# A change to a kernel

A Trainium2 kernel in raw Bass. Each change is traced through the code before it is run; then its result is given, and at the end why.

## The inputs

From the reference program:

~~~python
D_MODEL = 1024
BATCH = 1
SEQ = 512
DEPTH = 1
HEAD_DIM = 64
ATT_SLOTS = 8
DIL_PATTERNS = ((128, 1), (512, 4), (2048, 16))
N_DIL = 3
ATT_SUBHEADS = ATT_SLOTS * N_DIL
ATT_BLOCK = 128
ATT_Q = ATT_SUBHEADS * HEAD_DIM
ATT_KV = ATT_SLOTS * HEAD_DIM
ALIBI_MAX_EXP = 8.0
CONV_CH = 512
CONV_K = 31
MLSTM_HEADS = 4
MLSTM_DH = 128
MLSTM_W = MLSTM_HEADS * MLSTM_DH
MLSTM_CONV_K = 4
MLSTM_CHUNK = 128
N_BRANCH = 3
N_GROUPS_MOE = 4
EXPERTS_PER_GROUP = 8
N_EXPERTS = N_GROUPS_MOE * EXPERTS_PER_GROUP
TOP_K = 2
D_EXPERT = 256
MOE_BLOCK = 128
PLE_DIM = 256
EPS = 1e-6
SPLITS = (ATT_Q, ATT_KV, ATT_KV, 2 * CONV_CH, MLSTM_W, MLSTM_W, MLSTM_W, MLSTM_W,
          MLSTM_HEADS, MLSTM_HEADS, N_BRANCH * D_MODEL)
D_IN = sum(SPLITS)
SPLIT_IDX = tuple(int(c) for c in np.cumsum(SPLITS)[:-1])
kernel_name = "hybrid_dilated_conv_mlstm_hmoe"
~~~

The reference program's inputs, by name, type and shape:

~~~text
x: float32 [1, 512, 1024]
p: float32 [1, 1, 512, 256]
g_mix: float32 [1, 1024]
w_in: float32 [1, 1024, 8712]
conv_w: float32 [1, 31, 512]
conv_b: float32 [1, 512]
conv_ln_g: float32 [1, 512]
conv_ln_b: float32 [1, 512]
mlstm_conv_w: float32 [1, 4, 1024]
mlstm_conv_b: float32 [1, 1024]
mlstm_i_bias: float32 [1, 4]
mlstm_f_bias: float32 [1, 4]
w_br_att: float32 [1, 512, 1024]
w_br_conv: float32 [1, 512, 1024]
w_br_mlstm: float32 [1, 512, 1024]
w_out: float32 [1, 1024, 1024]
g_ffn: float32 [1, 1024]
w_router_g: float32 [1, 1024, 4]
b_router_g: float32 [1, 4]
w_router_e: float32 [1, 1024, 32]
b_router_e: float32 [1, 32]
w_exp_gate: float32 [1, 32, 1024, 256]
w_exp_up: float32 [1, 32, 1024, 256]
w_exp_down: float32 [1, 32, 256, 1024]
g_ple: float32 [1, 1024]
w_ple_gate: float32 [1, 1024, 1024]
w_ple_proj: float32 [1, 256, 1024]
g_final: float32 [1024]
~~~

## The kernel

This version passes the check below. Parts that the changes do not touch are left out, as marked.

~~~python
from contextlib import ExitStack
import numpy as np
import concourse.bass as bass
from concourse import mybir
F32 = mybir.dt.float32
F32R = mybir.dt.float32r
I32 = mybir.dt.int32
ALU = mybir.AluOpType
ACT = mybir.ActivationFunctionType
AXX = mybir.AxisListType.X
P = 128
D = 1024
SEQ = 512
T = SEQ // P
KD = D // P
# ... lines 16 to 19 left out
ROUNDS = 4
CH = 512
CONV_K = 31
MCONV_K = 4
DH = 128
NGROUP, PER_GROUP = 4, 8
NEXP = NGROUP * PER_GROUP
# ... lines 27 to 39 left out
RING = 7
ROWS = 4
# ... lines 42 to 52 left out
G_MIX, G_FFN, G_PLE, CONV_W, CONV_B, LN_G, LN_B, MCONV, EPS_COL, IF_BIAS, NCHAN = (
# ... lines 54 to 57 left out
        at, n = _C[name]
# ... lines 59 to 86 left out
def build(nc, x, consts, chan, g_mix, r_bias, g_final, w_cm, w_tm, w_if, w_gate, w_branch, w_out,
# ... lines 88 to 91 left out
    with ExitStack() as ctx:
# ... lines 93 to 102 left out
        chn = sb("chn", [P, NCHAN])
        yT = sb("yT", [P, 3, ROUNDS, SEQ])
        arena = sb("arena", [P, 128 * 256])
        def parts_in(name, tensor, shape, skip=0):
            return nc.alloc_sbuf_tensor_at(name, shape, F32R, offset=offset_of[tensor] + 4 * skip)
# ... lines 108 to 115 left out
        banks = [ctx.enter_context(nc.psum_tensor(f"bank{i}", [P, 512], F32)) for i in range(8)]
        PA, PB, S_1, S_4, S_16, TR, OUT, MM = banks
# ... lines 118 to 121 left out
        class Place:
            def __init__(self, kib, memory=arena):
                self.at = int(kib * 256)
                self.memory = memory
            def take(self, *shape):
                n = int(np.prod(shape))
                piece = self.memory[:, self.at:self.at + n]
                self.at += n
                assert self.at <= 128 * 256
                names = "abc"[:len(shape)]
                if len(shape) > 1:
                    piece = piece.rearrange(f"p ({' '.join(names)}) -> p {' '.join(names)}",
                                            **dict(zip(names, shape)))
                return piece
        pl = Place(0)
# ... lines 137 to 151 left out
        pl = Place(76)
# ... lines 153 to 160 left out
        ym = pl.take(T, P)
        sgo = pl.take(T, P)
        assert pl.at + KD * P <= 128 * 256
        cm_high_b = parts_in("cm_high_b", "arena", [P, KD * P], -(-pl.at // 8) * 8)[:, :]
        rows = Place(20).take(5, SEQ)
        xn = Place(4).take(T, D)
        gmix_row = Place(33).take(D)
        if_sum, forget, forget_log = (Place(10 + 2 * i).take(SEQ) for i in range(3))
        w_if_low = Place(64).take(KD, 36)
        wg = [Place(48).take(3, KD * P), Place(66).take(3, KD * P)]
        wb = [Place(60).take(3, 4 * P), Place(78).take(3, 4 * P)]
        wo = Place(88).take(2, KD, 512)
        lnt = Place(66).take(ROUNDS, SEQ)
        sgl = Place(92).take(ROUNDS, SEQ)
        pl = Place(112)
        rst = pl.take(SEQ)
        lnr = pl.take(SEQ)
# ... lines 178 to 184 stand in the diff
        down_w = [Place(32).take(2048), yflat[:, 4096:6144]] + [Place(at).take(2048) for at in (40, 112, 104)]\
            + [x_flat[:, 0:2 * D], x_flat[:, 2 * D:4 * D]]
# ... lines 187 to 198 stand in the diff
        wtm_high = x_parts[:, 0:3 * D].rearrange("p (k c) -> p k c", k=KD)
        w_if_high = x_parts[:, 0:KD * 36].rearrange("p (k c) -> p k c", k=KD)
        w_if_low_parts = Place(16, low_parts).take(KD, 36)
        cm_high = [cm_high_b, x_parts[:, 3 * D:4 * D]]
        gate_high = [x_parts[:, br * D:(br + 1) * D] for br in range(3)]
        wcm_low = Place(0, low_parts).take(4, KD * P)
        wtm_low = Place(16, low_parts).take(KD, 3 * P)
        wg_low = [Place(at, low_parts).take(3, KD * P) for at in (0, 18)]
        wb_low = [Place(at, low_parts).take(3, 4 * P) for at in (12, 30)]
        y_high = [Place(at, y_parts).take(ROUNDS, SEQ) for at in (14, 0, 22)]
        wb_high = [x_parts[:, 3 * D:3 * D + 512], x_parts[:, 3 * D + 512:4 * D], Place(30, y_parts).take(4 * P)]
# ... lines 210 to 217 stand in the diff
        wo_high = [parts_in(f"wo_high{half}", "arena", [P, KD, 512], at * 256)[:, :, :] for half, at in enumerate((48, 64))]
        wo_low = parts_in("wo_low", "arena", [P, 2, KD, 512], 88 * 256)
# ... lines 220 to 228 stand in the diff
        xr = [mflat[:, b * 512:(b + 1) * 512] for b in range(ROWS)]
        yr = [mflat[:, (ROWS + b) * 512:(ROWS + b + 1) * 512] for b in range(ROWS)]
        x2_halves = x2_rows.rearrange("s (h c) -> (s h) c", h=2)
        expert_halves = expert_rows.rearrange("s (h c) -> (s h) c", h=2)
        GU, HT, Y, HIT, HIT_WEIGHT, OVER_HIT = (MM, S_1), S_4, (OUT, S_16), PA, S_16, PB
        RANKS, LAST_RANKS, TOTALS = PA[:, 0:2 * NEXP], S_4[:, 0:2 * NEXP], MM[:, 64:64 + NEXP]
# ... lines 235 to 308 left out
        rounded = sem("rounded")
        h_rounded = sem("h_rounded")
# ... lines 311 to 313 left out
        gate_split = sem("gate_split")
# ... lines 315 to 374 left out
        pw_loaded = sem("pw_loaded")
        ple_mm = sem("ple_mm")
        ple_copied = [sem("ple_first_half_copied"), sem("ple_second_half_copied")]
        up_loaded = [sem(f"up_loaded{b}") for b in range(RING)]
# ... lines 379 to 383 left out
        up_done = sem("up_done")
        gate_sig = sem("gate_sig")
        gate_mul = sem("gate_mul")
        h_swished = sem("h_swished")
        h_turned = sem("h_turned")
        hx_ready = sem("hx_ready")
        down_done = sem("down_done")
        y_scaled = sem("y_scaled")
        rows_scattered = [sem(f"rows_scattered{b}") for b in range(ROWS)]
        ov_w = sem("ov_w")
# ... lines 394 to 396 left out
        pg_loaded = [sem("pg_first_loaded"), sem("pg_second_loaded")]
# ... lines 398 to 401 left out
        h3_split = sem("h3_split")
# ... lines 403 to 415 left out
        WO_ROUNDED = ROUNDS * (CM_ORDER + 1) + 3 * KD
        MERGED_ROUNDED, WO_REST_ROUNDED, PG_ROUNDED = (WO_ROUNDED + q * KD for q in (1, 2, 3))
        WO_SPLIT, MERGED_SPLIT, WO_REST_SPLIT, PG_SPLIT = (3 * KD + q * KD for q in range(4))
# ... lines 419 to 422 left out
        def _(sp):
            sp.dma_start(chn[:, :], chan).then_inc(chan_loaded, 16)
# ... lines 425 to 456 left out
            def gate_weights(slot, dt):
                sp.dma_start(wg[slot], w_gate[dt, :, :, :]).then_inc(mw_loaded[slot], 16)
            def branch_weights(slot, dt):
                sp.dma_start(wb[slot], w_branch[dt, :, :, :]).then_inc(bw_loaded[slot], 16)
            def merge_weights(slot, dt):
                gate_weights(slot, dt)
                branch_weights(slot, dt)
            sp.wait_ge(cm_done, CM_CREDIT + ROUNDS * CM_ORDER)
            gate_weights(0, 0)
            sp.wait_ge(tm_done, ROUNDS * T)
            branch_weights(0, 0)
# ... lines 468 to 474 stand in the diff
                    sp.dma_start(up_w[n % RING][:, part], w_expert[n, :, part]).then_inc(up_loaded[n % RING], 16)
            def down_weights(n):
                sp.dma_start(down_w[n % DOWN_RING], w_expert[n, :, 4096:6144]).then_inc(down_loaded[n % DOWN_RING], 16)
# ... lines 478 to 487 left out
            down_weights(RING)
# ... lines 489 to 515 left out
            sp.wait_ge(x2_squared, 2 * T)
            sp.wait_ge(x2_turned, 2 * T + 1)
            down_weights(6)
            for n in range(RING, NEXP):
# ... lines 520 to 526 stand in the diff
                    down_weights(n - 1)
            sp.wait_ge(down_done, NEXP - DOWN_RING)
            down_weights(NEXP - 1)
# ... lines 530 to 542 stand in the diff
                sp.wait_ge(rows_scattered[b], SCATTERED)
            with sp.If(n_over > 0):
                with sp.Fori(0, MAX_OVER) as j:
                    with sp.If(j < n_over):
# ... lines 547 to 561 stand in the diff
                                 expert_rows[k * SEQ + t * P:k * SEQ + (t + 1) * P, :]).then_inc(rows_loaded[t], 16)
                if t == 1:
                    sp.dma_start(gfin_sb, g_final.partition_broadcast(P)).then_inc(params_loaded, 16)
            for t in range(T - 1):
# ... lines 566 to 570 left out
            sp.dma_start(out[(T - 1) * P:T * P, 512:D], x_sb[:, T - 1, 512:D]).then_inc(stored, 16)
            sp.wait_ge(stored, (T + 1) * 16)
        @block.scalar
        def _(act):
            roots = [0]
            def root(dst, total, squared, count):
                roots[0] += 1
                act.wait_ge(squared, count)
                act.activation(dst, total, ACT.Sqrt, scale=1.0 / D, bias=chn[:, EPS_COL:EPS_COL + 1]).then_inc(rooted, 1)
# ... lines 580 to 590 left out
            def round_cm(r, n):
                act.wait_ge(matrix_then_down_loaded[n % 4], (2 * r + n // 4 + 1) * 16)
                act.wait_ge(cm_done, CM_CREDIT + r * CM_ORDER + n - 1)
                act.activation(cm_high[n % 2], wcm[:, n % 4, :], ACT.Copy).then_inc(rounded, 1)
            def round_gate(s, br):
                act.activation(gate_high[br], wg[s][:, br, :], ACT.Copy).then_inc(rounded, 1)
            def h_rounding(t):
                for half in range(2):
                    act.wait_ge(x_turned, 2 * t + half + 1)
                    act.activation(h_high[:, 4 * half:4 * half + 4, t * P:(t + 1) * P],
                                   turn_banks[t][half][:, :].rearrange("p (k s) -> p k s", k=4), ACT.Copy).then_inc(h_rounded, 1)
# ... lines 602 to 606 left out
            act.activation(w_if_high, w_if_low, ACT.Copy).then_inc(w_if_rounded, 1)
# ... lines 608 to 611 left out
            def forget_gate():
                act.wait_ge(if_projected, 1)
                act.activation(forget[0:4, :], MM[32:36, :], ACT.Identity, bias=chn[32:36, IF_BIAS:IF_BIAS + 1]).then_inc(act_step, 1)
# ... lines 615 to 617 left out
                act.activation(forget_log[0:4, :], forget_log[0:4, :], ACT.Exp, scale=-1.0).then_inc(act_step, 1)
                act.wait_ge(act_step, 3)
                act.activation(forget_log[0:4, :], forget_log[0:4, :], ACT.Ln, bias=1.0).then_inc(act_step, 1)
            def bound_exponent():
                act.wait_ge(prefix_ready, 7)
                act.activation(rows[0:4, 4, :], rows[0:4, 3, :], ACT.Exp, scale=-1.0).then_inc(act_step, 1)
            def tile_out(r, n):
                act.wait_ge(cm_done, CM_CREDIT + r * CM_ORDER + n + 1)
                dst, scale = {0: (raw[:, 0, MCONV_K - 1:], 1.0), 1: (raw[:, 1, MCONV_K - 1:], 1.0),
# ... lines 627 to 631 left out
                act.activation(dst, (PA, PB)[n % 2][:, :], ACT.Copy, scale=scale).then_inc(bank_read[n % 2], 1)
            def gate_out(r):
                act.wait_ge(cm_done, CM_CREDIT + r * CM_ORDER + 3)
                act.activation(sgt, PA[:, :], ACT.Copy).then_inc(bank_read[0], 1)
# ... lines 636 to 638 left out
            def round_tm(r):
                act.wait_ge(tm_loaded, (r + 1) * 16)
                act.activation(wtm_high, wtm, ACT.Copy).then_inc(rounded, 1)
            def probs_copy(r, u):
                n = (u % 4 + 1) * P
                act.wait_ge(probs_turned, r * 8 + u + 1)
                act.activation(pT_sb[:, u % 2, 0:n], TR[:, 0:n], ACT.Copy).then_inc(pt_ready, 1)
            def outputs_copy(r, branch):
                if branch == MEMORY:
                    act.wait_ge(ym_turned, r + 1)
                    act.activation(yT[:, 0, r, :], MM[:, :], ACT.Copy).then_inc(y_ready, 1)
                else:
                    act.wait_ge(att_turned, r + 1)
                    act.activation(yT[:, 1, r, :], TR[:, :], ACT.Copy).then_inc(y_ready, 1)
# ... lines 653 to 673 left out
            def memory_weights(r, j):
                at, width = M_AT[j], (T - j) * P
                act.wait_ge(mbd_ready, r + 1)
                act.activation(wm[:, at:at + P], mbd[:, j * P:(j + 1) * P], ACT.Exp,
                               bias=ucol[:, j, r:r + 1], scale=-1.0).then_inc(m_weights, 1)
                if j < T - 1:
                    act.activation(wm[:, at + P:at + width], mb[:, r, (j + 1) * P:], ACT.Exp,
                                   bias=ucol[:, j, r:r + 1], scale=-1.0).then_inc(m_weights, 1)
            def token_out(r, u):
                act.wait_ge(tm_done, r * T + u + 1)
                act.activation(tmv[:, u, 0:3 * P], (PA, PB)[u % 2][:, 0:3 * P], ACT.Copy).then_inc(bank_read[u % 2], 1)
# ... lines 685 to 706 left out
            def round_branch(dt, br):
                if dt:
                    act.wait_ge(branch_done, 3 * (dt - 1) + br + 1)
                act.activation(wb_high[br], wb[dt % 2][:, br, :], ACT.Copy).then_inc(branch_rounded, 1)
            def last_units(r):
                token_out(r, 0)
                for u in range(8):
# ... lines 714 to 722 left out
                    if u == 6:
# ... lines 724 to 726 left out
                        act.activation(lnr, lnr, ACT.Exp, scale=-0.5).then_inc(ln_root, 1)
                    if u == 7:
                        out_gate()
                    if u == 5:
                        act.wait_ge(y_ready, FREE + 2 * r)
                        act.activation(y_high[0][:, 0:r, :], yT[:, 0, 0:r, :], ACT.Copy).then_inc(y_rounded, 1)
# ... lines 733 to 738 left out
                    if u == 4:
                        for c in range(ROUNDS):
                            act.wait_ge(ln_step, c + 1)
                            act.activation(lnt[:, c], yT[:, 2, c, :], ACT.Square).then_inc(ln_act, 1)
                probs_copy(r, 7)
                act.activation(y_high[1][:, 0:r, :], yT[:, 1, 0:r, :], ACT.Copy).then_inc(y_rounded, 1)
                def conv_gate(c):
                    act.wait_ge(ln_step, 6 + c)
                    act.activation(sgl[:, c], yT[:, 2, c, :], ACT.Sigmoid, scale=chn[:, LN_G + c:LN_G + c + 1],
                                   bias=chn[:, LN_B + c:LN_B + c + 1]).then_inc(ln_act, 1)
# ... lines 749 to 752 left out
                act.activation(y_high[0][:, r, :], yT[:, 0, r, :], ACT.Copy).then_inc(y_rounded, 1)
# ... lines 754 to 757 left out
                act.activation(y_high[1][:, r, :], yT[:, 1, r, :], ACT.Copy).then_inc(y_rounded, 1)
# ... lines 759 to 776 left out
            def conv_rounded(c):
                act.wait_ge(yconv_ready, c + 1)
                act.activation(y_high[2][:, c, :], yT[:, 2, c, :], ACT.Copy).then_inc(y_rounded, 1)
            def wo_rounding(half, first, end):
                for k in range(first, end):
                    act.activation(wo_high[half][:, k, :], wo[:, half, k, :], ACT.Copy).then_inc(rounded, 1)
            def merged_rounding(dt):
                act.wait_ge(merged, FREE + dt + 1)
                act.activation(merged_high[:, dt, :], merged_T[:, dt, :], ACT.Copy).then_inc(rounded, 1)
            for dt in range(KD):
                for br in range(3):
# ... lines 788 to 793 left out
                    act.activation(sgm[:, br], (PA, PB, S_16)[br][:, :], ACT.Sigmoid).then_inc(gate_read, 1)
# ... lines 795 to 814 left out
            for i in range(2 * T):
# ... lines 816 to 821 left out
                if i >= T:
                    act.wait_ge(x2_squared, i + 1)
                    act.wait_ge(mean_ready, 1)
                    act.activation(rr2[:, t:t + 1], ss2[:, t:t + 1], ACT.Sqrt, scale=1.0 / D,
# ... lines 826 to 830 left out
            def gate_sigmoid(n, b2):
                act.wait_ge(up_done, n + 1)
                act.activation(sgx[b2], GU[b2][:, 0:P], ACT.Sigmoid, scale=table_w(1, n)).then_inc(gate_sig, 1)
            def hidden_copy(n, b2):
                act.wait_ge(h_turned, n + 1)
                act.activation(hx[b2], HT[:, 0:P].rearrange("p (j s) -> p j s", j=2), ACT.Copy).then_inc(hx_ready, 1)
            def scale_rows(n, b2, slot, scattered):
                act.wait_ge(down_done, n + 1)
                if scattered is not None:
# ... lines 840 to 851 stand in the diff
                if n < NEXP:
                    gate_sigmoid(n, n % 2)
# ... lines 854 to 871 stand in the diff
                with act.Fori(0, MAX_OVER) as j:
                    with act.If(j < n_over):
                        gate_sigmoid(NEXP + j, 0)
                        hidden_copy(NEXP + j, 0)
                        scale_rows(NEXP + j, 0, 0, SCATTERED + j * 16)
            def h3_rounding(t):
                for half in range(2):
                    act.wait_ge(x3_turned, 2 * t + half + 1)
                    act.activation(h_high[:, 4 * half:4 * half + 4, t * P:(t + 1) * P],
                                   (S_16, OUT)[half][:, :].rearrange("p (k s) -> p k s", k=4), ACT.Copy).then_inc(h_rounded, 1)
# ... lines 882 to 887 stand in the diff
                act.activation(junk3, x_sb[:, t, :], ACT.Square, accum_out=ss3[:, t:t + 1]).then_inc(x3_squared, 1)
            root(rr3, ss3, x3_squared, T)
            act.wait_ge(tail_rstd, 1)
            for t in range(T - 1):
                if t == T - 2:
                    h3_rounding(T - 1)
                for half in range(2):
# ... lines 895 to 897 left out
                    act.activation(sg6[:, t % 2, half * 512:(half + 1) * 512],
                                   (PA, PB, S_1, S_4)[(2 * t + half) % 4][:, :],
                                   ACT.Sigmoid, scale=rr3[:, t:t + 1]).then_inc(pg_sig, 1)
# ... lines 901 to 905 left out
            for piece, cols in enumerate(LAST_COLUMNS):
# ... lines 907 to 909 left out
                act.activation(sg6[:, 1, cols], (S_1, S_4, PA)[piece][:, 0:cols.stop - cols.start],
                               ACT.Sigmoid, scale=rr3[:, T - 1:T]).then_inc(pg_sig, 1)
# ... lines 912 to 916 left out
            act.activation(x_sb[:, T - 1, 0:512], ple_rows[T - 1][:, 0:512], ACT.Copy, scale=rr4[:, T - 1:T]).then_inc(x4_ready, 1)
        @block.tensor
        def _(pe):
            def mm(out, lhsT, rhs, start=True, stop=True):
                return pe.matmul(out, lhsT, rhs, start=start, stop=stop)
# ... lines 922 to 936 left out
            def first_column_tile():
                pe.wait_ge(rounded, 1)
                pe.wait_ge(h_split, 1)
                for k in range(KD):
                    pe.wait_ge(h_rounded, 2 * T - 1 + k // 4)
# ... lines 942 to 962 left out
            def column_tile(r, n):
                pe.wait_ge(cm_split, r * CM_ORDER + n + 1)
                pe.wait_ge(bank_read[n % 2], FREE + 6 * r + n // 2)
                for k in range(KD):
                    part = slice(k * P, (k + 1) * P)
# ... lines 968 to 970 left out
            def token_tile(r, u):
# ... lines 972 to 974 left out
                for k in range(KD):
                    part = slice(u * P, (u + 1) * P)
# ... lines 977 to 1006 left out
            def memory_scores(r, j):
# ... lines 1008 to 1012 left out
                mm(MM[:, 0:(T - j) * P], qk[:, 1, j * P:(j + 1) * P], qk[:, 0, j * P:]).then_inc(m_scores, 1)
# ... lines 1014 to 1017 left out
            def merge_gate(dt, br, first=0, end=KD):
                s = dt % 2
                pe.wait_ge(gate_split, 3 * dt + br + 1)
                if dt:
                    pe.wait_ge(gate_read, 3 * (dt - 1) + br + 1)
                for k in range(first, end):
                    part = slice(k * P, (k + 1) * P)
# ... lines 1025 to 1028 left out
            def merge_branch(dt, br):
# ... lines 1030 to 1035 left out
                for k in range(4):
                    part = slice(k * P, (k + 1) * P)
# ... lines 1038 to 1074 left out
            def memory_out(r):
                pe.wait_ge(negmax_ready, r * 8 + 8)
                pe.wait_ge(m_weighted, (r + 1) * T)
                for i in range(T):
                    bank, at = (S_1, S_4)[i // 2], (i % 2) * (DH + 1)
# ... lines 1080 to 1132 left out
            def project(i, first=0, end=3 * KD):
                half, tokens = i // T, slice(i % T * P, (i % T + 1) * P)
                bank = (PA, PB, S_1, S_4)[i % 4]
                if i >= T and first == 0:
                    pe.wait_ge(x2_ready, i - 3)
                if i == T:
                    pe.wait_ge(rounded, WO_REST_ROUNDED + KD)
                for n, (part, k) in list(enumerate(last_tile_last if i == 0 else by_part))[first:end]:
                    if i == 0 and part == 0:
                        pe.wait_ge(rounded, MERGED_ROUNDED + k + 1)
                    if i == 0 and part == 1 and k in (0, KD - 1):
                        pe.wait_ge(gate_split, WO_SPLIT + KD)
                    if i == 0 and part == 2:
                        pe.wait_ge(gate_split, MERGED_SPLIT + k + 1)
                    if i == T and n == KD:
                        pe.wait_ge(gate_split, WO_REST_SPLIT + KD)
# ... lines 1149 to 1191 left out
            for i in range(T + 1, 2 * T):
# ... lines 1193 to 1196 left out
                else:
# ... lines 1198 to 1200 left out
                    mm(RANKS[:, NEXP:], ones, tmp[:, 0, :], False, True).then_inc(routing_mm, 1)
# ... lines 1202 to 1230 left out
            mm(LAST_RANKS, const("upper"), tmp[:, 2:T, :], False, True).then_inc(routing_mm, 1)
# ... lines 1232 to 1255 left out
            def up(n, b2, w, gu_free, between=None):
                pe.wait_ge(xT_ready, n + 1)
                gu_free()
                for k in range(KD):
                    if k == KD // 2 and between:
                        between()
                    for side in range(2):
                        last = mm(GU[b2][side * BLK:(side + 1) * BLK, 0:2 * P], xT[b2][:, k % 4, k // 4, :],
                                  w[:, k * 512 + side * 2 * P:k * 512 + (side + 1) * 2 * P], k == 0, k == KD - 1)
                last.then_inc(up_done, 1)
            def turn_hidden(n, b2):
                pe.wait_ge(h_swished, n + 1)
                pe.transpose(HT[:, 0:P], hs[b2], ident).then_inc(h_turned, 1)
            def down(n, b2, w, y_free):
                pe.wait_ge(hx_ready, n + 1)
                y_free()
                for j in range(2):
                    for side in range(2):
                        at = j * 1024 + side * 512
                        last = mm(Y[b2][side * BLK:(side + 1) * BLK, :], hx[b2][:, j, :], w[:, at:at + 512], j == 0, j == 1)
                last.then_inc(down_done, 1)
            def nothing():
                pass
            turn_block(0, 0, rows_gathered[0], 16, first=True)
# ... lines 1280 to 1312 stand in the diff
                        turn_block(NEXP + j, 0, ov_gathered, (j + 1) * 16)
# ... lines 1314 to 1326 stand in the diff
                        pe.wait_ge(pg_sig, n - 3)
                    elif n < 2:
                        pe.wait_ge(ple_copied[n], T)
                    bank, tokens = (PA, PB, S_1, S_4)[n % 4], slice(t * P, (t + 1) * P)
# ... lines 1331 to 1349 stand in the diff
                        turn_rows(t + 1, x3_ready, t + 3, x3_turned, h3_split)
            pe.wait_ge(pg_sig, 5)
            for at, bank in ((0, S_4), (256, PA)):
# ... lines 1353 to 1360 stand in the diff
        def _(dve):
            steps = [0]
            def chain(ins):
                steps[0] += 1
# ... lines 1365 to 1372 left out
            def h_out(t, banks2, turned, gain, ready_sem):
                for half in range(2):
                    dve.wait_ge(turned, 2 * t + half + 1)
                    dve.tensor_tensor(hT[:, 4 * half:4 * half + 4, t * P:(t + 1) * P],
                                      banks2[half][:, :].rearrange("p (k s) -> p k s", k=4),
                                      chn[:, gain + 4 * half:gain + 4 * half + 4].unsqueeze(2).to_broadcast([P, 4, P]),
                                      ALU.mult).then_inc(ready_sem, 1)
            rooted_seen = [0]
            def rstd(root, total, done=None, offset=EPS):
# ... lines 1382 to 1384 left out
                dve.tensor_scalar(total, total, 1.0 / D, offset, ALU.mult, ALU.add).then_inc(dve_step, 1)
# ... lines 1386 to 1401 left out
            def h_remainder(t):
                for half in range(2):
                    dve.wait_ge(h_rounded, 2 * t + half + 1)
                    part = (slice(None), slice(4 * half, 4 * half + 4), slice(t * P, (t + 1) * P))
                    dve.tensor_tensor(h_low[part], turn_banks[t][half][:, :].rearrange("p (k s) -> p k s", k=4),
                                      h_high[part].bitcast(F32), ALU.subtract).then_inc(h_split, 1)
# ... lines 1408 to 1415 left out
            def low_part(high, low, weights, rounded_before, done):
                dve.wait_ge(rounded, rounded_before + 1)
                dve.tensor_tensor(low, weights, high.bitcast(F32), ALU.subtract).then_inc(done, 1)
# ... lines 1419 to 1430 left out
            dve.tensor_tensor(w_if_low_parts, w_if_low, w_if_high.bitcast(F32), ALU.subtract).then_inc(w_if_split, 1)
# ... lines 1432 to 1434 left out
            dve.tensor_scalar(if_sum[0:4, :], MM[0:4, :], chn[0:4, IF_BIAS:IF_BIAS + 1], None, ALU.add).then_inc(prefix_ready, 1)
# ... lines 1436 to 1441 left out
            dve.tensor_tensor(rows[0:4, 1, :], if_sum[0:4, :], rows[0:4, 3, :], ALU.subtract).then_inc(prefix_ready, 1)
# ... lines 1443 to 1451 left out
            def conv_steps(r, first, end):
                for j in range(first, end):
# ... lines 1454 to 1463 left out
                    if j == CONV_K - 1:
                        dve.wait_ge(conv_step, (r + 1) * CONV_K)
                        dve.tensor_tensor(yT[:, 2, r, :], cacc[:, 0], cacc[:, 1], ALU.add).then_inc(conv_ready, 1)
            def gated_input(r):
                dve.wait_ge(gate_open, r + 1)
                dve.wait_ge(cm_done, CM_CREDIT + r * CM_ORDER + 4)
                dve.tensor_tensor(ypad[:, CONV_K - 1:], PB[:, :], sgt, ALU.mult).then_inc(bank_read[1], 1)
# ... lines 1471 to 1565 left out
            def branch_low(dt, br):
                dve.wait_ge(branch_rounded, 3 * dt + br + 1)
                dve.tensor_tensor(wb_low[dt % 2][:, br, :], wb[dt % 2][:, br, :], wb_high[br].bitcast(F32),
                                  ALU.subtract).then_inc(branch_split, 1)
# ... lines 1570 to 1623 left out
            for c in range(ROUNDS):
                dve.wait_ge(y_rounded, 5 + c)
                dve.tensor_tensor(y_low[:, 2, c, :], yT[:, 2, c, :], y_high[2][:, c, :].bitcast(F32),
                                  ALU.subtract).then_inc(y_split, 1)
# ... lines 1628 to 1635 left out
            def wo_remainder(half, first, end):
                for k in range(first, end):
                    dve.wait_ge(rounded, (WO_ROUNDED, WO_REST_ROUNDED)[half] + k + 1)
                    dve.tensor_tensor(wo_low[:, half, k, :], wo[:, half, k, :], wo_high[half][:, k, :].bitcast(F32),
                                      ALU.subtract).then_inc(gate_split, 1)
            def merged_remainder(dt):
                dve.wait_ge(rounded, MERGED_ROUNDED + dt + 1)
                dve.tensor_tensor(merged_low[:, dt, :], merged_T[:, dt, :], merged_high[:, dt, :].bitcast(F32),
                                  ALU.subtract).then_inc(gate_split, 1)
# ... lines 1645 to 1669 left out
            def add_x2(i):
# ... lines 1671 to 1675 left out
                for first, end in pieces:
                    part = x_sb[:, t, half * 512 + first:half * 512 + end]
                    dve.tensor_tensor(part, part, (PA, PB, S_1, S_4)[i % 4][:, first:end], ALU.add).then_inc(x2_ready, 1)
# ... lines 1679 to 1700 left out
            def ranked(first, counts, ready):
                tiles = slice(first, first + 2)
# ... lines 1703 to 1745 left out
            dve.tensor_scalar(mean_halves, square_halves, 1.0 / D, EPS, ALU.mult, ALU.add).then_inc(mean_ready, 1)
# ... lines 1747 to 1761 left out
            dve.tensor_tensor(per[:, 0, 1, :].unsqueeze(2), best[:, :, 1:2], best[:, :, 0:1], ALU.subtract).then_inc(picked, 1)
# ... lines 1763 to 1823 left out
            def turned_block(n, b2):
                dve.wait_ge(rows_turned, n + 1)
                dve.tensor_tensor(xT[b2], TR[:, :].rearrange("p (k h s) -> p k h s", k=KD // 2, h=2),
                                  chn[:, G_FFN:G_FFN + KD].rearrange("p (h k) -> p k h", h=2).unsqueeze(3)
                                  .to_broadcast([P, KD // 2, 2, BLK]),
                                  ALU.mult).then_inc(xT_ready, 1)
            def swiglu(n, b2):
                dve.wait_ge(gate_sig, n + 1)
# ... lines 1832 to 1837 stand in the diff
                    turned_block(n + 1, (n + 1) % 2)
                swiglu(n, n % 2)
                if n == 0:
                    over_slots()
                if n == 1:
                    over_experts()
                if n == 3:
                    over_rows()
# ... lines 1846 to 1863 stand in the diff
                        turned_block(NEXP + j, 0)
                        swiglu(NEXP + j, 0)
            def h3_remainder(t):
                for half in range(2):
                    dve.wait_ge(h_rounded, KD + 2 * t + half + 1)
                    part = (slice(None), slice(4 * half, 4 * half + 4), slice(t * P, (t + 1) * P))
                    dve.tensor_tensor(h_low[part], (S_16, OUT)[half][:, :].rearrange("p (k s) -> p k s", k=4),
                                      h_high[part].bitcast(F32), ALU.subtract).then_inc(h3_split, 1)
            for t in range(T):
                dve.wait_ge(rows_loaded[t], 48)
                for cols in (slice(0, D),) if t else (slice(0, 512), slice(512, D)):
                    if cols.start:
                        dve.wait_ge(gmix_then_rows_loaded, 48)
# ... lines 1877 to 1886 stand in the diff
            for t in range(T - 1):
                if t == T - 2:
                    h3_remainder(T - 1)
                for half in range(2):
                    cols = slice(half * 512, (half + 1) * 512)
                    dve.wait_ge(pg_sig, 2 * t + half + 1)
                    if t == 0:
                        dve.wait_ge(ple_copied[half], T)
                    chain(dve.tensor_tensor(ple_rows[t][:, cols], ple_rows[t][:, cols], sg6[:, t % 2, cols], ALU.mult))
                dve.tensor_tensor(x_sb[:, t, :], x_sb[:, t, :], ple_rows[t], ALU.add).then_inc(x4_ready, 1)
# ... lines 1897 to 1923 left out
        def _(pool):
# ... lines 1925 to 1967 left out
            for n in range(NEXP):
                slot = n % ROWS
# ... lines 1970 to 1972 left out
                pool.wait_ge(y_scaled, n + 1)
# ... lines 1974 to 1979 left out
            with pool.If(n_over > 0):
                with pool.Fori(0, MAX_OVER) as j:
                    with pool.If(j < n_over):
# ... lines 1983 to 1987 left out
                        pool.wait_ge(y_scaled, NEXP + 1 + j)
# ... lines 1989 to 1995 left out
def layout(a):
    f = lambda n: a[n][0]
    c = np.ascontiguousarray
    def tiles(w):
        return w.reshape(-1, P, w.shape[-1]).transpose(1, 0, 2)
# ... lines 2001 to 2024 left out
    gate_up = np.stack([f("w_exp_gate"), f("w_exp_up")], 2).reshape(NEXP, KD, P, 2, 2, P)
    experts = np.concatenate([
        gate_up.transpose(0, 2, 1, 4, 3, 5).reshape(NEXP, P, -1),
        f("w_exp_down").reshape(NEXP, 2, P, D).transpose(0, 2, 1, 3).reshape(NEXP, P, -1)], -1)
    return {k: c(v) for k, v in {
# ... lines 2030 to 2035 left out
        "w_cm": np.stack([np.stack(x) for x in cm]).reshape(ROUNDS, 8, P, KD * P),
        "w_tm": np.stack(tm),
        "w_if": w_if.reshape(P, -1),
        "w_gate": np.stack([np.stack(x, 1) for x in gate]).reshape(KD, P, 3, KD * P),
        "w_branch": np.stack([np.stack(x, 1) for x in branch]).reshape(KD, P, 3, 4 * P),
# ... lines 2041 to 2047 stand in the diff
def kernel(**inputs):
    import numpy as _np
    import concourse.bacc as _bacc
# ... lines 2051 to 2057 left out
    args.append(nc.dram_tensor("out_0", (SEQ, D), F32, kind="ExternalOutput").ap())
    build(nc, *args)
    r = _run(nc, [{f"in_{n}": v for n, v in arrays.items()}], core_ids=[0])
    return r.results[0]["out_0"].reshape(1, SEQ, D)
~~~

## The check

Each version is built for the chip and then run in the instruction-level simulator with its race detector on. The run must end, and the outputs must be finite and agree with the reference within bounds. A version can fail by a data race, a semaphore race, a deadlock, NaN or inf, wrong values, a read of memory that it has not written, or a refusal by the build. The simulator fills memory that was never written with NaN and refuses most reads of bytes that still belong to an earlier tile.

## Change 1, to the kernel above

~~~diff
--- before.py
+++ after.py
@@ -178,7 +178,7 @@
         sgm = Place(24).take(3, SEQ)
         merged_T = Place(0).take(KD, SEQ)
         yflat = yT[:, :, :, :].rearrange("p b r s -> p (b r s)")
-        ple_rows = [Place(at, memory).take(D) for at, memory in ((16, yflat), (20, yflat), (16, arena), (20, arena))]
+        ple_rows = [yflat[:, t * D:(t + 1) * D] for t in range(T)]
         x_flat = x_sb[:, :, :].rearrange("p t d -> p (t d)")
         hT_flat = hT[:, :, :].rearrange("p k s -> p (k s)")
         up_w = [Place(16).take(4096), yflat[:, 0:4096]] + [Place(at).take(4096) for at in (48, 88, 0, 64)] + [hT_flat]
@@ -187,12 +187,17 @@
         early_down = [Place(120).take(2048), Place(80).take(2048)]
         down_w += early_down
         DOWN_RING, IN_ORDER = len(down_w), 20
+        PLE_FROM = 23
+        UP_SLOT = [n % RING for n in range(PLE_FROM)] + [3, 4, 5, 6, 0, 3, 4, 5, 6]
+        UP_BEFORE = [n - RING for n in range(PLE_FROM)] + [17, 18, 19, 20, 21, 23, 24, 25, 26]
+        def up_count(n):
+            return sum(16 * (1 + (m in (4, 5))) for m in range(n + 1) if UP_SLOT[m] == UP_SLOT[n])
         CM_LOADS = 2 * ROUNDS * 16
         def down_count(n):
             return (0, 0, 0, 0, 16, CM_LOADS, CM_LOADS, CM_LOADS, CM_LOADS)[n % DOWN_RING] + (n // DOWN_RING + 1) * 16
-        pg_w = [Place(0).take(4096), Place(24).take(4096)]
-        pg_low = [parts_in("pg_low0", "arena", [P, 4096])[:, :], parts_in("pg_low1", "arena", [P, 4096], 24 * 256)[:, :]]
-        pg_high = [parts_in("pg_high0", "yT", [P, 4096])[:, :], parts_in("pg_high1", "arena", [P, 4096], 40 * 256)[:, :]]
+        pg_w = [Place(16).take(4096), Place(0).take(4096)]
+        pg_low = [parts_in("pg_low0", "arena", [P, 4096], 16 * 256)[:, :], parts_in("pg_low1", "arena", [P, 4096])[:, :]]
+        pg_high = [parts_in("pg_high0", "arena", [P, 4096], 32 * 256)[:, :], parts_in("pg_high1", "arena", [P, 4096], 112 * 256)[:, :]]
         work = cst[:, 5 * P:5 * P + 1792]
         xT = [work[:, b * 512:(b + 1) * 512].rearrange("p (k h s) -> p k h s", k=KD // 2, h=2) for b in range(2)]
         h_high, h_low = mT_parts, hT_parts
@@ -210,8 +215,8 @@
         hx = [work[:, 1024 + b * P:1024 + (b + 1) * P].rearrange("p (j s) -> p j s", j=2) for b in range(2)]
         sgx = [work[:, 1280 + b * P:1280 + (b + 1) * P] for b in range(2)]
         hs = [work[:, 1536 + b * P:1536 + (b + 1) * P] for b in range(2)]
-        pple_w = hT_flat[:, 0:2 * D].rearrange("p (k d) -> p k d", k=2)
-        p_in = hT_flat[:, 2 * D:2 * D + 2 * SEQ].rearrange("p (k s) -> p k s", k=2)
+        pple_w = Place(48).take(2, D)
+        p_in = Place(56).take(2, SEQ)
         junk1, junk3 = bias_flat[:, 0:D], Place(72).take(D)
         junk2 = nc.alloc_sbuf_tensor_at("junk2", [P, 512], mybir.dt.bfloat16, offset=offset_of["cst"] + 4 * (5 * P + 1536))[:, :]
         h2_piece = work[:, 1024:1536].rearrange("p (k s) -> p k s", k=4)
@@ -220,9 +225,7 @@
         merged_low = parts_in("merged_low", "arena", [P, KD, SEQ])
         merged_high = mT_parts
         sg6 = Place(76).take(2, D)
-        pl = Place(96)
-        yk01, yk23 = pl.take(2, 2, D), Place(56).take(2, 2, D)
-        yk = [yk01[:, 0], yk01[:, 1], yk23[:, 0], yk23[:, 1]]
+        yk = [Place(at).take(2, D) for at in (96, 104, 64, 88)]
         gfin_sb = Place(84).take(D)
         turn_banks = ((PA, PB), (S_1, S_4), (S_16, TR), (OUT, MM))
         mflat = mT[:, :, :].rearrange("p k s -> p (k s)")
@@ -468,7 +471,8 @@
             sp.wait_ge(y_ready, FREE + 2 * ROUNDS)
             merge_weights(1, 1)
             def up_weights(n):
-                sp.dma_start(up_w[n % RING], w_expert[n, :, 0:4096]).then_inc(up_loaded[n % RING], 16)
+                slot = UP_SLOT[n]
+                sp.dma_start(up_w[slot], w_expert[n, :, 0:4096]).then_inc(up_loaded[slot], 16)
             def up_weights_in_halves(n):
                 for half in range(2):
                     part = slice(half * 2048, (half + 1) * 2048)
@@ -520,7 +524,11 @@
                 if DOWN_RING <= n < IN_ORDER:
                     sp.wait_ge(down_done, n + 1 - DOWN_RING)
                     down_weights(n)
-                sp.wait_ge(up_done, n + 1 - RING)
+                if n == PLE_FROM:
+                    sp.wait_ge(up_done, n + 1 - RING)
+                    sp.dma_start(pple_w, w_pp).then_inc(pw_loaded, 16)
+                    sp.dma_start(p_in, pT).then_inc(pw_loaded, 16)
+                sp.wait_ge(up_done, UP_BEFORE[n] + 1)
                 up_weights(n)
                 if n > IN_ORDER:
                     sp.wait_ge(down_done, n - DOWN_RING)
@@ -530,13 +538,9 @@
             def x2_row_back(t):
                 sp.dma_start(x_sb[:, t, :], x2_rows[t * P:(t + 1) * P, :]).then_inc(rows_loaded[t], 16)
             sp.wait_ge(up_done, 28)
-            sp.dma_start(pple_w, w_pp).then_inc(pw_loaded, 16)
-            sp.dma_start(p_in, pT).then_inc(pw_loaded, 16)
             sp.dma_start(pg_w[0], w_pg[0, :, :]).then_inc(pg_loaded[0], 16)
-            sp.wait_ge(down_done, 29)
-            sp.dma_start(pg_w[1], w_pg[1, :, :]).then_inc(pg_loaded[1], 16)
-            for t in range(2):
-                x2_row_back(t)
+            sp.wait_ge(down_done, 25)
+            x2_row_back(0)
             sp.wait_ge(routed, 1)
             n_over = sp.value_load(ctl[0:1, 0:1], min_val=0, max_val=MAX_OVER)
             for b in range(ROWS):
@@ -547,15 +551,17 @@
                         sp.wait_ge(down_done, NEXP + j)
                         e = sp.value_load(ctl[0:1, bass.ds(j + 1, 1)], min_val=0, max_val=NEXP - 1)
                         sp.dma_start(up_w[3], w_expert[e, :, 0:4096]).then_inc(ov_w, 16)
-                        sp.dma_start(down_w[3], w_expert[e, :, 4096:6144]).then_inc(ov_w, 16)
+                        sp.dma_start(down_w[4], w_expert[e, :, 4096:6144]).then_inc(ov_w, 16)
                 sp.wait_ge(ov_all, 1)
             for t in range(T):
-                if t >= 2:
+                if t:
                     x2_row_back(t)
                 if t == 0:
                     for cols, loaded in ((slice(0, 512), rows_loaded[0]), (slice(512, D), gmix_then_rows_loaded)):
                         for k in range(2):
                             sp.dma_start(yk[0][:, k, cols], expert_rows[k * SEQ:k * SEQ + P, cols]).then_inc(loaded, 16)
+                    sp.wait_ge(up_done, 30)
+                    sp.dma_start(pg_w[1], w_pg[1, :, :]).then_inc(pg_loaded[1], 16)
                     continue
                 for k in range(2):
                     sp.dma_start(yk[t][:, k, :],
@@ -840,12 +846,15 @@
                     act.wait_ge(rows_scattered[slot], scattered)
                 act.activation(yr[slot], Y[b2][:, :], ACT.Copy, scale=table_w(0, n)).then_inc(y_scaled, 1)
             act.wait_ge(table_ready, 2)
-            def round_pg(k):
-                b, part = k // 4, slice(k % 4 * D, (k % 4 + 1) * D)
-                if k % 4 == 0:
-                    act.wait_ge(pg_loaded[b], 16)
-                act.activation(pg_high[b][:, part], pg_w[b][:, part], ACT.Copy,
-                               scale=chn[:, G_PLE + k:G_PLE + k + 1]).then_inc(rounded, 1)
+            def round_pg(half):
+                act.wait_ge(pg_loaded[half], 16)
+                for k in range(KD):
+                    part = slice(k * 512, (k + 1) * 512)
+                    act.activation(pg_high[half][:, part], pg_w[half][:, part], ACT.Copy,
+                                   scale=chn[:, G_PLE + k:G_PLE + k + 1]).then_inc(rounded, 1)
+            def ple_out(t):
+                act.wait_ge(ple_mm, 2 * t + 1)
+                act.activation(ple_rows[t][:, 0:512], PA[:, :], ACT.Copy).then_inc(ple_copied[0], 1)
             for n in range(NEXP + 1):
                 if n:
                     hidden_copy(n - 1, (n - 1) % 2)
@@ -854,18 +863,12 @@
                 if n:
                     m = n - 1
                     scale_rows(m, m % 2, m % ROWS, m // ROWS * 16 if m >= ROWS else None)
+                if PLE_FROM < n < NEXP and (n - PLE_FROM) % 2:
+                    ple_out((n - PLE_FROM) // 2)
                 if n == OVER_KNOWN:
                     act.wait_ge(routed, 1)
                     n_over = act.value_load(ctl[0:1, 0:1], min_val=0, max_val=MAX_OVER)
-            act.wait_ge(up_done, 27)
-            act.wait_ge(down_done, 30)
-            def ple_out(t):
-                act.wait_ge(ple_mm, 2 * t + 1)
-                act.activation(ple_rows[t][:, 0:512], PA[:, :], ACT.Copy).then_inc(ple_copied[0], 1)
-            for t in range(T):
-                ple_out(t)
-                round_pg(2 * t)
-                round_pg(2 * t + 1)
+            round_pg(0)
             for b in range(ROWS):
                 act.wait_ge(rows_scattered[b], SCATTERED)
             with act.If(n_over > 0):
@@ -882,6 +885,9 @@
             for t in range(T):
                 if t < 2:
                     h3_rounding(t)
+                if t == 0:
+                    act.wait_ge(down_done, 31)
+                    round_pg(1)
                 act.wait_ge(x3_ready, t + 2)
                 if t:
                     act.wait_ge(x3_squared, t)
@@ -1280,33 +1286,37 @@
             def expert_down(n):
                 pe.wait_ge(down_loaded[n % DOWN_RING], down_count(n))
                 down(n, n % 2, down_w[n % DOWN_RING], nothing if n < 2 else lambda: pe.wait_ge(y_scaled, n - 1))
-            for n in range(NEXP):
-                pe.wait_ge(up_loaded[n % RING], (n // RING + 1 + (n % RING in (4, 5))) * 16)
-                up(n, n % 2, up_w[n % RING], nothing if n < 2 else lambda: pe.wait_ge(h_swished, n - 1),
-                   between=(lambda: turn_hidden(n - 1, (n - 1) % 2)) if n else None)
+            def turns(n):
+                if n:
+                    turn_hidden(n - 1, (n - 1) % 2)
                 if n + 1 < NEXP:
                     slot = (n + 1) % ROWS
                     turn_block(n + 1, slot, rows_gathered[slot], ((n + 1) // ROWS + 1) * 16)
+            def ple(t, half):
+                if t:
+                    pe.wait_ge(ple_copied[half], t)
+                for k in range(2):
+                    last = mm((PA, PB)[half][:, :], p_in[:, k, t * P:(t + 1) * P],
+                              pple_w[:, k, half * 512:(half + 1) * 512], k == 0, k == 1)
+                last.then_inc(ple_mm, 1)
+            for n in range(NEXP):
+                pe.wait_ge(up_loaded[UP_SLOT[n]], up_count(n))
+                up(n, n % 2, up_w[UP_SLOT[n]], nothing if n < 2 else lambda: pe.wait_ge(h_swished, n - 1),
+                   between=lambda: turns(n))
                 if n == 3:
                     over_table()
                 if n:
                     expert_down(n - 1)
+                if n == PLE_FROM + 1:
+                    pe.wait_ge(pw_loaded, 32)
+                if PLE_FROM < n < NEXP - 1:
+                    ple(*divmod(n - PLE_FROM - 1, 2))
                 if n == OVER_KNOWN:
                     pe.wait_ge(routed, 1)
                     n_over = pe.value_load(ctl[0:1, 0:1], min_val=0, max_val=MAX_OVER)
             turn_hidden(NEXP - 1, (NEXP - 1) % 2)
             expert_down(NEXP - 1)
-            def ple(t):
-                for half in range(2):
-                    if t:
-                        pe.wait_ge(ple_copied[half], t)
-                    for k in range(2):
-                        last = mm((PA, PB)[half][:, :], p_in[:, k, t * P:(t + 1) * P],
-                                  pple_w[:, k, half * 512:(half + 1) * 512], k == 0, k == 1)
-                    last.then_inc(ple_mm, 1)
-            pe.wait_ge(pw_loaded, 32)
-            for t in range(T):
-                ple(t)
+            ple(T - 1, 1)
             with pe.If(n_over > 0):
                 with pe.Fori(0, MAX_OVER) as j:
                     with pe.If(j < n_over):
@@ -1314,13 +1324,10 @@
                         pe.wait_ge(ov_w, (j + 1) * 32)
                         up(NEXP + j, 0, up_w[3], lambda: pe.wait_ge(h_swished, NEXP + j))
                         turn_hidden(NEXP + j, 0)
-                        down(NEXP + j, 0, down_w[3], lambda: pe.wait_ge(y_scaled, NEXP + j))
+                        down(NEXP + j, 0, down_w[4], lambda: pe.wait_ge(y_scaled, NEXP + j))
             pe.wait_ge(y_scaled, NEXP)
             turn_rows(0, x3_ready, 1, x3_turned, h3_split)
             for t in range(T):
-                pe.wait_ge(h_rounded, KD + 2 * (t + 1))
-                if t == 0:
-                    pe.wait_ge(rounded, PG_ROUNDED + KD)
                 for half in range(2):
                     n = 2 * t + half
                     if n >= 4:
@@ -1331,19 +1338,22 @@
                     if n == 2 * T - 1:
                         break
                     def weights(parts, k):
-                        at = (k % 4) * D + half * 512
-                        return parts[k // 4][:, at:at + 512]
+                        return parts[half][:, k * 512:(k + 1) * 512]
                     for k in range(KD):
+                        if half == 0 and k % 4 == 0:
+                            pe.wait_ge(h_rounded, KD + 2 * t + k // 4 + 1)
+                        if t == 0:
+                            pe.wait_ge(rounded, PG_ROUNDED + half * KD + k + 1)
                         mm(bank[:, :], h_high[:, k, tokens], weights(pg_high, k), k == 0, False)
+                    for k in range(KD):
+                        if half == 0 and k % 4 == 0:
+                            pe.wait_ge(h3_split, 2 * t + k // 4 + 1)
+                        mm(bank[:, :], h_low[:, k, tokens], weights(pg_high, k), False, False)
                     if n == 1:
                         turn_rows(1, x3_ready, 3, x3_turned, h3_split)
-                    if half == 0:
-                        pe.wait_ge(h3_split, 2 * (t + 1))
                     for k in range(KD):
-                        mm(bank[:, :], h_low[:, k, tokens], weights(pg_high, k), False, False)
-                    for k in range(KD):
-                        if n == 0:
-                            pe.wait_ge(gate_split, PG_SPLIT + k + 1)
+                        if t == 0:
+                            pe.wait_ge(gate_split, PG_SPLIT + half * KD + k + 1)
                         last = mm(bank[:, :], h_high[:, k, tokens], weights(pg_low, k), False, k == KD - 1)
                     last.then_inc(pg_mm, 1)
                     if half == 0 and 0 < t < T - 1:
@@ -1353,8 +1363,8 @@
                 by_weights = [(turned, parts, k) for turned, parts in ((h_high, pg_high), (h_low, pg_high), (h_high, pg_low))
                               for k in range(KD)]
                 for m, (turned, parts, k) in enumerate(by_weights):
-                    column = (k % 4) * D + 512 + at
-                    last = mm(bank[:, 0:256], turned[:, k, (T - 1) * P:T * P], parts[k // 4][:, column:column + 256],
+                    column = k * 512 + at
+                    last = mm(bank[:, 0:256], turned[:, k, (T - 1) * P:T * P], parts[1][:, column:column + 256],
                               m == 0, m == 3 * KD - 1)
                 last.then_inc(pg_mm, 1)
         @block.vector
@@ -1832,6 +1842,9 @@
                 dve.tensor_tensor(sgx[b2], GU[b2][:, 0:P], sgx[b2], ALU.mult).then_inc(gate_mul, 1)
                 dve.wait_ge(gate_mul, n + 1)
                 dve.tensor_tensor(hs[b2], GU[b2][:, P:2 * P], sgx[b2], ALU.mult).then_inc(h_swished, 1)
+            def ple_second_half(t):
+                dve.wait_ge(ple_mm, 2 * t + 2)
+                dve.tensor_copy(ple_rows[t][:, 512:D], PB[:, :]).then_inc(ple_copied[1], 1)
             turned_block(0, 0)
             for n in range(NEXP):
                 if n + 1 < NEXP:
@@ -1846,18 +1859,16 @@
                 if n == OVER_KNOWN:
                     dve.wait_ge(routed, 1)
                     n_over = dve.value_load(ctl[0:1, 0:1], min_val=0, max_val=MAX_OVER)
-            def pg_remainder(k):
-                b, part = k // 4, slice(k % 4 * D, (k % 4 + 1) * D)
-                dve.wait_ge(rounded, PG_ROUNDED + k + 1)
-                dve.scalar_tensor_tensor(pg_low[b][:, part], pg_w[b][:, part], chn[:, G_PLE + k:G_PLE + k + 1],
-                                         pg_high[b][:, part].bitcast(F32), ALU.mult, ALU.subtract).then_inc(gate_split, 1)
-            def ple_second_half(t):
-                dve.wait_ge(ple_mm, 2 * t + 2)
-                dve.tensor_copy(ple_rows[t][:, 512:D], PB[:, :]).then_inc(ple_copied[1], 1)
-            for t in range(3):
-                ple_second_half(t)
-                pg_remainder(2 * t)
-                pg_remainder(2 * t + 1)
+                if n > PLE_FROM + 1 and (n - PLE_FROM) % 2 == 0:
+                    ple_second_half((n - PLE_FROM) // 2 - 1)
+            def pg_remainders(half):
+                for k in range(KD):
+                    part = slice(k * 512, (k + 1) * 512)
+                    dve.wait_ge(rounded, PG_ROUNDED + half * KD + k + 1)
+                    dve.scalar_tensor_tensor(pg_low[half][:, part], pg_w[half][:, part], chn[:, G_PLE + k:G_PLE + k + 1],
+                                             pg_high[half][:, part].bitcast(F32), ALU.mult, ALU.subtract).then_inc(gate_split, 1)
+            ple_second_half(T - 1)
+            pg_remainders(0)
             with dve.If(n_over > 0):
                 with dve.Fori(0, MAX_OVER) as j:
                     with dve.If(j < n_over):
@@ -1877,10 +1888,8 @@
                     chain(dve.tensor_tensor(x_sb[:, t, cols], x_sb[:, t, cols], yk[t][:, 0, cols], ALU.add))
                     dve.tensor_tensor(x_sb[:, t, cols], x_sb[:, t, cols], yk[t][:, 1, cols], ALU.add).then_inc(x3_ready, 1)
                 if t == 0:
-                    ple_second_half(3)
                     h3_remainder(0)
-                    for k in range(6, KD):
-                        pg_remainder(k)
+                    pg_remainders(1)
                 if t == 1:
                     h3_remainder(1)
             rstd(rr3, ss3, (tail_rstd, 1))
@@ -2041,7 +2050,7 @@
         "w_out": tiles(f("w_out")).reshape(P, KD, 2, 512).transpose(0, 2, 1, 3),
         "w_router": tiles(np.concatenate([f("w_router_g"), f("w_router_e")], -1)),
         "w_expert": experts,
-        "w_pg": tiles(f("w_ple_gate")).reshape(P, 2, -1).transpose(1, 0, 2),
+        "w_pg": tiles(f("w_ple_gate")).reshape(P, KD, 2, 512).transpose(2, 0, 1, 3).reshape(2, P, KD * 512),
         "w_pp": tiles(f("w_ple_proj")),
         "pT": tiles(f("p")[0].T),
     }.items()}
~~~

### Trace

1. Hunks in order.
   - `ple_rows` moves to `yflat[:, t*D:(t+1)*D]`.
   - `PLE_FROM = 23`, `UP_SLOT`, `UP_BEFORE` and `up_count` are new.
   - `pg_w`, `pg_low` and `pg_high` move to arena 16/0, 16/0 and 32/112 KiB.
   - `pple_w` and `p_in` move to arena 48 and 56. `yk` moves to 96, 104, 64, 88.
   - SP: up loads go by `UP_SLOT`; the ple loads come at n == 23; the tail waits change; overflow down weights use `down_w[4]`; `pg_w[1]` is loaded later.
   - ACT: `round_pg(half)` has eight pieces; `ple_out` is inside the expert loop.
   - PE: `turns` sits in the middle of `up`; `ple(t, half)` is inside the loop; gate waits are finer.
   - DVE: `ple_second_half` is inside the loop; `pg_remainders(half)` is new.
   - Host: `w_pg` is laid out by column half.

2. Are the up slots safe? The nine entries for n = 23..31 are slots 3,4,5,6,0,3,4,5,6, with predecessors 17,18,19,20,21,23,24,25,26. Slots 17%7=3, 18→4, 19→5, 20→6 and 21→0 agree. `sp.wait_ge(up_done, UP_BEFORE[n] + 1)` is 18 for n=23 and 27 for n=31, so each previous reader has finished. `up_count(28)` sums slot 3 over m = 3,10,17,23,28, giving 80. For n=4 it gives 32, as the old expression did. Only one load per slot is in flight. Closed.

3. Are the ple operands free? `pple_w` takes 48-56 KiB and `p_in` 56-60, inside slot 2 (48-64). Slot 2's last user is n=16, and SP waits for `up_done` 17 first. `ple_rows` covers `yflat` 0:4096, which is slot 1, last read by `up(22)`. The first write follows `ple_mm` 1, which PE issues after `up(24)`; PE matmuls complete in order. The two loads share `pw_loaded`, but PE waits for the full 32. Closed.

4. Gate weights. `pg_w[0]` at 16-32 is slot 0, last used by n=27; SP waits for `up_done` 28. `pg_w[1]` at 0-16 is slot 4, last used by n=29; SP waits for 30. `pg_high[0]` at 32-48 covers down slots 0 and 2 (n=27, 29). `pg_high[1]` at 112-128 covers down slots 3 and 7 (n=30, 25). ACT has passed `down_done` 32 in `scale_rows(31)` before either rounding. `pg_low` overwrites `pg_w` piece by piece, after `rounded` shows that ACT's read is over. Closed.

5. Tail rows. `x2_row_back(0)` writes `x_flat[0:1024]`, down slot 5, last used by n=23; `down_done` 25 covers it. `yk` takes 96-104, 104-112, 64-72 and 88-96, with `junk3` 72-76, `sg6` 76-84 and `gfin_sb` 84-88: no overlap. SP has waited for all scatters, and the last of them follows `y_scaled` 32. Overflow uses 88-104 and 104-112, and `yk[0]` and `yk[1]` are loaded after `ov_all`. `rows_loaded[0]` gets 16+32 = 48. Closed.

6. Does `turns` inside `up` break anything? For n=0 it runs `turn_block(1)`; for n=10, `turn_hidden(9)` and `turn_block(11)`; for n=31, only `turn_hidden(30)`. TR and HT are banks other than GU, so the open sums keep their bits. DVE's `turned_block(n+1)` overwrites the xT half that `up(n-1)` read, and `rows_turned` n+2 comes after that on PE. The turn of n+1 already preceded `expert_down(n - 1)`, so no wait on that down is added. The gather's omitted lines are not judged. No cycle appears in the printed lines.

7. ple on PE and ACT. PE runs `divmod(n-24, 2)`: n=24 is (0,0), 27 is (1,1), 30 is (3,0), and `ple(T - 1, 1)` follows the loop as the eighth increment. ACT runs n=24,26,28,30 → t=0,1,2,3, each once, waiting for 1,3,5,7. PE at n=26 waits for `ple_copied[0]` 1, which ACT gives in its iteration 24. Closed.

8. ple on DVE. The condition is `n > PLE_FROM + 1 and (n - PLE_FROM) % 2 == 0`, with argument `(n - PLE_FROM) // 2 - 1`. n=25 gives 0, 27 gives 1, 29 gives 2, and n=31 gives 8//2-1 = 3. So t=3 is already copied inside the loop, and after the loop stands `ple_second_half(T - 1)`, again t=3. Five copies are issued for four tiles.

9. Does the copy at n=31 deadlock? It waits for `ple_mm` 8, which PE gives after `turn_hidden(31)` and `expert_down(31)`. Those need `h_swished` 32, already issued by `swiglu(31)`, and ACT's `hidden_copy(31)`. Nothing there needs a later DVE instruction. No hang.

10. Does the repeat spoil PB or values? It reads PB again. PE's n=1 gate matmuls write PB after `ple_copied[1]` reaches 4, which the first copy of t=3 already meets. Yet before n=1, PE passes n=0, whose third pass waits for `gate_split` from `pg_remainders(0)`, later than the repeat on DVE's FIFO. PB is thus intact and the same bytes are written. Overflow work uses MM, S_4, OUT and TR. Values are right.

11. Is the repeat ordered with the first copy? Both write `ple_rows[3][:, 512:D]`. Between them stands only `dve.wait_ge(ple_mm, 2 * t + 2)`, i.e. 8, already met before the first copy. Nothing waits for `ple_copied[1]` 4 in between. Two writes to the same 2 KiB per partition therefore follow each other on DVE with no semaphore. The Trainium skill's VectorE page says the drain between ops is not a data-visibility fence; it measures a read after write, not a write after write. The kernel itself guards the analogous case on ACT: `act.wait_ge(x3_squared, t)` before rewriting `junk3` waits for ACT's own earlier write to that scratch and has no other visible use. That points to a detector which wants such write pairs ordered. This suspicion stays open as a race.

12. Remaining places. The host's `transpose(2, 0, 1, 3)` yields [2, P, 8*512], matching `weights` with `k*512` and the final `column = k * 512 + at`. PE's waits `PG_ROUNDED + half*KD + k + 1` and `PG_SPLIT + half*KD + k + 1` match sixteen increments each. At t=0 ACT does `h3_rounding(0)`, then `round_pg(1)`; SP loads `pg_w[1]` without needing either. PE's `turn_rows(1)` needs `x3_ready` 3, which DVE reaches after `pg_remainders(1)`, itself waiting only on ACT. No cycle. hT as slot 6 holds expert 31, and `h_low` is written only after the x3 turns, later on PE.

13. Weighing. Buffers, counts and waits close except the duplicated copy of tile 3, which every schedule contains. Its values are harmless, so it can fail only as an unordered write-write pair on `ple_rows[3][:, 512:1024]`. The forecast is a reported data race at the copy after the DVE loop. The doubt is whether two in-order DVE writes are reported.

Verdict before the run: it fails with a data race (chance of passing: 35 in 100).

### Result

The version failed with a data race.

~~~text
RaceCondition: Single-core race (core 0)
WRITE(yT) without proper synchronization with prior op WRITE(yT) which is DVE instruction #958, but this WRITE is only synchronized with DVE instructions through #957.
Prior Instruction I-7953 : DVE TensorCopy wait:S[ple_mm]>=8 out=[dt.float32@yT_set+3584:[[6144, 128], [1, 512]]] in=[dt.float32@bank1_set:[[512, 128], [1, 512]]]  update:S[ple_second_half_copied]++1
Current Instruction I-7955 : DVE TensorCopy wait:S[ple_mm]>=8 out=[dt.float32@yT_set+3584:[[6144, 128], [1, 512]]] in=[dt.float32@bank1_set:[[512, 128], [1, 512]]]  update:S[ple_second_half_copied]++1
  Fi
~~~

## Trying a fix

Steps 8 and 11 found this fault. I-7953 is the loop's copy at n == 31, I-7955 the repeated `ple_second_half(T - 1)`; both wait for `ple_mm` 8 and write offset 3584 = 3*1024 + 512. The second is synchronized only through #957, not with #958. The message is cut after "Fi".

~~~diff
--- before.py
+++ after.py
@@ -1868,5 +1868,4 @@
                     dve.scalar_tensor_tensor(pg_low[half][:, part], pg_w[half][:, part], chn[:, G_PLE + k:G_PLE + k + 1],
                                              pg_high[half][:, part].bitcast(F32), ALU.mult, ALU.subtract).then_inc(gate_split, 1)
-            ple_second_half(T - 1)
             pg_remainders(0)
             with dve.If(n_over > 0):
~~~

The loop still copies tiles 0 to 3 at n = 25, 27, 29 and 31, so `ple_copied[1]` ends at exactly 4, which both PE and DVE await. The wait for `ple_mm` 8 stays at the end of the loop, and no new cycle arises. No buffer moves. The remaining risk is a second race in the tail that the first report hid, since the relocated gate weights and rows come later; the printed waits appear to cover them. Chance of passing: 87 in 100.

The patched version passed the check.

The run confirms that one copy per tile clears the report and that no second fault shows in the simulator; the patched version was not run on a chip. The patch cures the fault: it removes the repeated write and adds no order. It gives up nothing of the change, since tile 3 is still copied inside the loop. By the printed code, ending the loop's condition before n == 31 and keeping the later call would also do.

## Why change 1 failed

The deciding rule comes from the message: for this checker, program order on DVE does not order two writes of the same bytes. Before the change, `for t in range(3)` and one later `ple_second_half(3)` wrote each tile once.

By the code, a chip would likely be unharmed: both copies move the same PB values, and the fifth increment meets only waits of at most T = 4.

The trace in hindsight. The forecast was right. Step 8 decided it by running the DVE condition to n = 31, and step 11 turned the repeat into an unordered write pair.

Step 2 is false where it says "Only one load per slot is in flight": `up_weights_in_halves` issues two loads on one semaphore, and `up_count` counts two for n = 4 and 5. The wait for the full sum keeps this safe.

The first run settles the doubt left in steps 11 and 13: two in-order DVE writes to the same bytes are reported. Step 11 inferred this from the `x3_squared` wait, which was a guess about the checker. Step 6 left the gather's omitted lines unjudged; the patched version passed, so no second fault showed there.

To carry over. When copies are moved into a loop and one call is kept after it, run the loop's condition at its last trip. If it yields the index that the later call also writes, look between the two for a wait that can pass only after the first write has completed, such as one on that write's own semaphore.
